# A change to a kernel

A Trainium2 kernel in Tile. Each change is traced through the code before it is run; then its result is given, and at the end why.

## The inputs

From the reference program:

~~~python
D_MODEL = 2048
BATCH = 1
SEQ = 1024
DEPTH = 1
A_HEADS = 8
A_HEAD_DIM = 128
A_WIDTH = A_HEADS * A_HEAD_DIM
CONV_WIDTH = 4
CHUNK_A = 64
B_GROUPS = 8
B_GROUP_DIM = 128
B_WIDTH = B_GROUPS * B_GROUP_DIM
CHUNK_B = 128
MIX_WIDTH = A_WIDTH + B_WIDTH
IN_SIZES = (3 * A_WIDTH, A_WIDTH, A_HEADS, A_HEADS, B_WIDTH, B_WIDTH, B_WIDTH)
IN_WIDTH = int(sum(IN_SIZES))
IN_SPLITS = tuple(int(s) for s in np.cumsum(IN_SIZES)[:-1])
EPS = 1e-6
kernel_name = "hymba_style_gdn_gmlp_hybrid"
_first_inputs = setup_inputs
_narrow_inputs = setup_inputs
~~~

The reference program's inputs, by name, type and shape:

~~~text
x: float32 [1, 1024, 2048]
norm_w: float32 [1, 2048]
w_in: float32 [1, 2048, 7184]
conv_w: float32 [1, 4, 3072]
a_log: float32 [1, 8]
dt_bias: float32 [1, 8]
head_norm_w: float32 [1, 128]
sgu_ln_w: float32 [1, 1024]
sgu_ln_b: float32 [1, 1024]
w_spatial: float32 [1, 8, 128, 128]
b_spatial: float32 [1, 8, 128]
w_out: float32 [1, 2048, 2048]
final_norm_w: float32 [2048]
~~~

## The kernel

This version passes the check below. Parts that the changes do not touch are left out, as marked.

~~~python
from contextlib import ExitStack
import concourse.bass as bass
import concourse.tile as tile
from concourse import mybir
from concourse.masks import make_identity
from concourse._compat import with_exitstack
F32 = mybir.dt.float32
F32R = mybir.dt.float32r
I32 = mybir.dt.int32
AF = mybir.ActivationFunctionType
ALU = mybir.AluOpType
AX = mybir.AxisListType
PSUM = bass.MemoryType.PSUM
DRAM = bass.MemoryType.DRAM
P = 128
DM = 2048
SEQ = 1024
T = 512
NHALF = SEQ // T
KT = DM // P
NT = T // P
H = 8
NG = 8
EPS = 1e-6
WARM = 8
@with_exitstack
def kernel_body(ctx, tc, x_tok, x_t, w_in, w_v0, w_vb, w_out, conv_w, norm_w, a_log, dt_bias,
                       hn_w, sgu_w, sgu_b, wsp_t, b_sp, fn_w, out):
    nc = tc.nc
    pool = lambda name, **kw: ctx.enter_context(tc.tile_pool(name=name, **kw))
    cst = pool("cst", bufs=1)
# ... lines 32 to 34 left out
    wk = pool("wk", bufs=2)
    sm = pool("sm", bufs=2)
    dr = pool("dr", bufs=2, space=DRAM)
    ps = pool("ps", bufs=1, space=PSUM)
    def proj_bank(name):
        return ps.tile([P, T], F32, tag="proj", bufs=3, name=name)
    def gen_bank(name):
        return ps.tile([P, T], F32, tag="gen", bufs=2, name=name)
    def bc(ap, shape):
        return ap.broadcast_to(shape)
    first = cst.tile([P, 1], F32, name="first")
    nc.vector.memset(first, 0.0)
    nc.scalar.copy(first, first)
    nw = cst.tile([P, KT], F32, name="nw")
    nc.scalar.dma_start(nw, norm_w)
    ident = cst.tile([P, P], F32, name="ident")
    make_identity(nc, ident)
    ones = cst.tile([P, P], F32, name="ones")
    nc.gpsimd.memset(ones, 1.0)
    bones = cst.tile([P, P], F32, name="bones")
    nc.gpsimd.memset(bones, 0.0)
    for c in range(2):
        nc.gpsimd.memset(bones[c * 64:(c + 1) * 64, c * 64:(c + 1) * 64], 1.0)
    tri = cst.tile([P, P], F32, name="tri")
    nc.gpsimd.affine_select(out=tri, in_=bones, compare_op=ALU.is_ge, fill=0.0, base=0,
                            pattern=[[1, P]], channel_multiplier=-1)
    up = cst.tile([P, 64], F32, name="up")
    nc.vector.tensor_copy(up[0:64, :], tri[0:64, 0:64])
    nc.vector.tensor_copy(up[64:128, :], tri[64:128, 64:128])
    cw = cst.tile([P, 24, 4], F32, name="cw")
    hnw = cst.tile([P, 1], F32, name="hnw")
    lnw = cst.tile([P, NG], F32, name="lnw")
    lnb = cst.tile([P, NG], F32, name="lnb")
    dtb = cst.tile([P, H], F32, name="dtb")
    ealog = cst.tile([P, H], F32, name="ealog")
    wmt = cst.tile([P, NG, P], F32, name="wmt")
    brow = cst.tile([P, NG, P], F32, name="brow")
    def conv_constants():
        nc.sync.dma_start(cw, conv_w)
        nc.sync.dma_start(dtb, dt_bias.partition_broadcast(P))
        nc.sync.dma_start(ealog, a_log.partition_broadcast(P))
    def late_constants():
        nc.sync.dma_start(hnw, hn_w)
        nc.sync.dma_start(lnw, sgu_w)
        nc.sync.dma_start(lnb, sgu_b)
        nc.sync.dma_start(wmt, wsp_t)
        nc.gpsimd.affine_select(out=wmt, in_=wmt, compare_op=ALU.is_ge, fill=0.0, base=0,
                                pattern=[[0, NG], [1, P]], channel_multiplier=-1)
        nc.sync.dma_start(brow, b_sp.partition_broadcast(P))
    warm = gen_bank("warm")
    for _ in range(WARM):
        nc.tensor.matmul(warm[:, 0:P], ones, ones, start=True, stop=True)
    state = cst.tile([P, H, P], F32, name="state")
    nc.gpsimd.memset(state, 0.0)
    tails = cst.tile([P, 24, 3], F32, name="tails")
    rstd = cst.tile([P, NHALF * NT], F32, name="rstd")
    tt = cst.tile([P, 2 * NT, P], F32, name="tt")
    nc.gpsimd.memset(tt, 0.0)
    mix_d = [dr.tile([2 * H, P, T], F32, name=f"mix_d{i}", bufs=1) for i in range(NHALF)]
    def rsqrt_(out_, a, shape, name):
        t_ = sm.tile(shape, F32, tag="rs_t", name=f"rst_{name}")
        m = sm.tile(shape, F32, tag="rs_m", name=f"rsm_{name}")
        nc.vector.tensor_scalar(out_.bitcast(I32), a.bitcast(I32), -0.5, 1597463007.0, op0=ALU.mult, op1=ALU.add)
        nc.vector.tensor_scalar(m, a, -0.5, None, op0=ALU.mult)
        for _ in range(3):
            nc.vector.tensor_tensor(t_, out_, out_, op=ALU.mult)
            nc.vector.tensor_tensor(t_, t_, m, op=ALU.mult)
            nc.vector.scalar_tensor_tensor(out_, t_, 1.5, out_, op0=ALU.add, op1=ALU.mult)
    def split(hi, lo, src):
        nc.scalar.copy(hi, src)
        nc.vector.tensor_tensor(lo, src, hi.bitcast(F32), op=ALU.subtract)
    xsq = {}
    def x_load(hf, k):
        tags = (("cv", 3), ("ut", 2), ("gae", 3), ("kd", 3), ("pc", 4)) + ((), (("bv", 2), ("kc", 2)))[hf == 0]
        tag, bufs = tags[k % len(tags)]
        xr = wk.tile([P, T], F32, tag=tag, bufs=bufs, name=f"xr{hf}_{k}")
        nc.sync.dma_start(xr, x_t[hf, :, k, :])
        xh = act.tile([P, T], F32R, tag="ah", name=f"xh{hf}_{k}")
        xl = act.tile([P, T], F32R, tag="al", name=f"xl{hf}_{k}")
        nc.scalar.activation(xh, xr, AF.Copy, scale=nw[:, k:k + 1])
        nc.vector.scalar_tensor_tensor(xl, xr, nw[:, k:k + 1], xh.bitcast(F32), op0=ALU.mult, op1=ALU.subtract)
        def squares():
            i = k % 2
            if k < 2:
                xsq[hf, i] = wk.tile([P, T], F32, tag="wq", bufs=2, name=f"xsq{hf}_{i}")
                nc.scalar.activation(xsq[hf, i], xr, AF.Square)
            else:
                nc.scalar.activation(xr, xr, AF.Square)
                (nc.vector, nc.gpsimd)[i].tensor_tensor(xsq[hf, i], xsq[hf, i], xr, op=ALU.add)
        return (xh, xl), squares
    def x_rstd(hf):
        nc.vector.tensor_tensor(xsq[hf, 0], xsq[hf, 0], xsq[hf, 1], op=ALU.add)
        yield W_RSTD
        sp = gen_bank(f"xs{hf}")
        for t in range(NT):
            nc.tensor.matmul(sp[:, t:t + 1], xsq[hf, 0][:, t * P:(t + 1) * P], ones[:, 0:1], start=True, stop=True)
        ms = sm.tile([P, NT], F32, tag="ms", name=f"ms{hf}")
        nc.vector.tensor_scalar(ms, sp[:, 0:NT], 1.0 / DM, EPS, op0=ALU.mult, op1=ALU.add)
        rsqrt_(rstd[:, hf * NT:(hf + 1) * NT], ms, [P, NT], f"x{hf}")
    def x_rows(hf):
        dg = wk.tile([P, NT, P], F32, tag="egr", bufs=1, name=f"dg{hf}")
        nc.vector.tensor_tensor(dg, bc(ident.unsqueeze(1), [P, NT, P]),
                                bc(rstd[:, hf * NT:(hf + 1) * NT].unsqueeze(2), [P, NT, P]), op=ALU.mult)
        rp = gen_bank(f"rp{hf}")
        nc.tensor.matmul(rp, ones, dg.rearrange("p t i -> p (t i)"), start=True, stop=True)
        rb = wk.tile([P, T], F32, tag="rb", bufs=1, name=f"rb{hf}")
        nc.scalar.copy(rb, rp)
        return rb
    def w_chunk(src, shape, name, keep=None):
        raw = wp.tile(shape, F32, tag="wr", bufs=3, name=f"wr{name}")
        nc.sync.dma_start(raw, src)
        hi, lo = keep or (wp.tile(shape, F32R, tag="wh", name=f"wh{name}"), wp.tile(shape, F32R, tag="wl", name=f"wl{name}"))
        split(hi, lo, raw)
        return hi, lo
    tasks = []
    def spawn(gen):
        n = next(gen, None)
        if n is not None:
            tasks.append([n, gen])
    def tick():
        for t_ in list(tasks):
            t_[0] -= 1
            if t_[0] <= 0:
                n = next(t_[1], None)
                if n is None:
                    tasks.remove(t_)
                else:
                    t_[0] = n
# ... lines 163 to 176 left out
    KH = 4
    V0 = 256 + 2 * H
    def w_tile(hf, ct, q):
        return w_chunk(w_in[ct, :, q * KH:(q + 1) * KH, :], [P, KH, P], f"{hf}_{ct}_{q}")
    def mm_k(acc, w, xs, k):
        hi, lo = w
        xh, xl = xs[k]
        kk, last = k % KH, k == KT - 1
        nc.tensor.matmul(acc, hi[:, kk, :], xh, start=(k == 0), stop=False)
        nc.tensor.matmul(acc, hi[:, kk, :], xl, start=False, stop=(last and lo is None))
        if lo is not None:
            nc.tensor.matmul(acc, lo[:, kk, :], xh, start=False, stop=last)
    def mm_chunk(acc, w, xs, q):
        for k in range(q * KH, (q + 1) * KH):
            mm_k(acc, w, xs, k)
            if k % 2 == 1 and k < KT - 1:
                tick()
    def project(hf, ct, xs, done):
        st = {}
        for q in range(KT // KH):
            def mm(w, q=q):
                if q == 0:
                    st["acc"] = proj_bank(f"acc{hf}_{ct}")
                mm_chunk(st["acc"], w, xs, q)
                if q == KT // KH - 1:
                    done(st["acc"])
                    tick()
            yield (lambda q=q: w_tile(hf, ct, q)), mm
    def first_tiles(hf, xs, env, done):
        accs, sqs = [], []
        for q in range(KT // 2):
            def prep(q=q):
                ks = slice(2 * q, 2 * q + 2)
                raw = wp.tile([P, 2, 2, P], F32, tag="wr", bufs=3, name=f"wrf{hf}_{q}")
                hi = wp.tile([P, 2, 2, P], F32R, tag="wh", name=f"whf{hf}_{q}")
                lo = wp.tile([P, 2, 2, P], F32R, tag="wl", name=f"wlf{hf}_{q}")
                sqs_, sqs[:] = list(sqs), []
                for i in range(2):
                    x, sq = x_load(hf, 2 * q + i)
                    xs.append(x)
                    sqs.append(sq)
                    nc.sync.dma_start(raw[:, i], w_in[(H, 0)[i], :, ks, :])
                    split(hi[:, i], lo[:, i], raw[:, i])
                vb = w_chunk(w_v0[q], [P, 2, V0], f"v0{hf}_{q}")
                for sq in sqs_ + (sqs if q == KT // 2 - 1 else []):
                    sq()
                if hf == 0 and q == 5:
                    conv_constants()
                return hi, lo, vb
            def mm(ws, q=q):
                hi, lo, (vh, vl) = ws
                if q == 0:
                    accs.extend(proj_bank(f"first{hf}_{i}") for i in range(3))
                    accs.extend(ps.tile([P, T], F32, tag="p1", bufs=2, name=f"first{hf}_{i}") for i in (3, 4))
                    accs.append(ps.tile([P, T], F32, tag="ds", bufs=1, name=f"first{hf}_5"))
# ... lines 232 to 251 left out
    def vsl(vn, t, c0, c1):
        return vn[c0 // T][:, t, c0 % T:c0 % T + c1 - c0]
    def task_gates(hf, accs, env, gt):
        ab = sm.tile([P, 2 * H, NT], F32, tag="ab", bufs=1, name=f"abv{hf}")
        for t in range(NT):
            nc.scalar.activation(ab[:, :, t], accs[t][:, 256:V0], AF.Copy, scale=rstd[:, hf * NT + t:hf * NT + t + 1])
        env["vn"] = [big.tile([P, NT, T], F32, tag="b8", name=f"vn{hf}_0")]
        env["st"] = sm.tile([P, NT, 4, 6], F32, tag="bst", bufs=1, name=f"bst{hf}")
        S8 = [P, H, NT]
        g8 = lambda nm: sm.tile(S8, F32, tag=f"g_{nm}", bufs=1, name=f"g{hf}_{nm}")
        fl = lambda ap: ap.rearrange("p h t -> p (h t)")
        beta, y, e, u, sp, d = g8("beta"), g8("y"), g8("e"), g8("u"), g8("sp"), g8("d")
# ... lines 264 to 266 left out
        nc.vector.tensor_scalar(beta, beta, 1.0, None, op0=ALU.add)
# ... lines 268 to 282 left out
        nc.vector.tensor_tensor(g, sp, bc(ealog.unsqueeze(2), S8), op=ALU.mult)
        nc.vector.tensor_scalar(g, g, -1.0, None, op0=ALU.mult)
        for t in range(NT):
            v = vsl(env["vn"], t, 0, 256)
            nc.scalar.copy(v, accs[t][:, 0:256])
            nc.vector.bn_stats(env["st"][:, t, 0, :], v)
        yield W_GATES
        gp = gen_bank(f"gp{hf}")
        gh = sm.tile([P, 2, 32], F32, tag="gh", bufs=1, name=f"gh{hf}")
        nc.vector.tensor_tensor(gh, bc(fl(g).unsqueeze(1), [P, 2, 32]), bc(bones[:, ::64].unsqueeze(2), [P, 2, 32]),
                                op=ALU.mult)
        nc.tensor.matmul(gp[:, 0:32], tri, fl(g), start=True, stop=True)
        nc.tensor.matmul(gp[:, 32:64], bones, fl(g), start=True, stop=True)
        nc.tensor.matmul(gp[:, 64:128], ones, gh.rearrange("p c k -> p (c k)"), start=True, stop=True)
        gc = sm.tile([P, 32], F32, tag="gs", bufs=1, name=f"gs{hf}")
        nc.scalar.copy(gc, gp[:, 0:32])
        eg, ekd = g8("eg"), g8("ekd")
        gam = sm.tile([P, 2, H, NT], F32, tag="gam", bufs=1, name=f"gam{hf}")
        nc.scalar.activation(fl(eg), gc, AF.Exp)
        nc.vector.tensor_tensor(fl(ekd), gp[:, 32:64], gc, op=ALU.subtract)
        nc.scalar.activation(ekd, ekd, AF.Exp)
        nc.scalar.activation(gam.rearrange("p c h t -> p c (h t)"), gp[:, 64:128].rearrange("p (c k) -> p c k", c=2), AF.Exp)
        yield 2
        gt.update(beta=beta, eg=eg, ekd=ekd, gam=gam)
        rp = gen_bank(f"gr{hf}")
        nc.tensor.transpose(out=rp[0:32, 0:P], in_=gc, identity=ident)
        nc.tensor.transpose(out=rp[0:32, P:2 * P], in_=fl(eg), identity=ident)
        rs = wk.tile([32, 2, P], F32, tag="tn", bufs=1, name=f"grs{hf}")
        nc.scalar.copy(rs, rp[0:32, 0:2 * P].rearrange("p (a c) -> p a c", a=2))
        gcd = dr.tile([2, H * NT, 64], F32, tag="gcd", name=f"gcd{hf}")
        egd = dr.tile([H, NT * P], F32, tag="egd", name=f"egd{hf}")
        nc.gpsimd.dma_start(gcd.rearrange("c a i -> a c i"), rs[:, 0, :].rearrange("p (c i) -> p c i", c=2))
        nc.gpsimd.dma_start(egd.rearrange("h (t i) -> (h t) i", i=P), rs[:, 1, :])
        em = big.tile([P, H * NT, 64], F32, tag="b8", name=f"em{hf}")
        for c in range(2):
            nc.gpsimd.dma_start(em[c * 64:(c + 1) * 64], gcd[c].partition_broadcast(64))
        yield 3
        for q in range(4):
            e4 = em[:, q * 8:(q + 1) * 8, :]
            nc.gpsimd.tensor_tensor(e4, e4, bc(gc[:, q * 8:(q + 1) * 8].unsqueeze(2), [P, 8, 64]), op=ALU.subtract)
            nc.vector.tensor_scalar(e4, e4, 0.0, None, op0=ALU.min)
            nc.scalar.activation(e4, e4, AF.Exp)
            nc.gpsimd.tensor_tensor(e4, e4, bc(up.unsqueeze(1), [P, 8, 64]), op=ALU.mult)
        gt.update(em=em, egd=egd)
    def scaled(acc, rb, name):
        a = wk.tile([P, T], F32, tag="pc", bufs=4, name=f"pc{name}")
        nc.vector.tensor_tensor(a, acc, rb, op=ALU.mult)
        return a
    def conv(hf, ct, acc, rb):
        acc = scaled(acc, rb, f"{hf}_{ct}")
        cv = wk.tile([P, T], F32, tag="cv", bufs=3, name=f"cv{hf}_{ct}")
        nc.scalar.activation(cv, acc, AF.Copy, scale=cw[:, ct, 3:4])
        for s in range(1, 4):
            w = cw[:, ct, 3 - s:4 - s]
            nc.vector.scalar_tensor_tensor(cv[:, s:], acc[:, :T - s], w, cv[:, s:], op0=ALU.mult, op1=ALU.add)
            if hf:
                nc.vector.scalar_tensor_tensor(cv[:, 0:s], tails[:, ct, 3 - s:3], w, cv[:, 0:s],
# ... lines 340 to 343 left out
    def swap(dst, src, y, name, eng, natural=False):
        yv = y if natural else y.rearrange("p (r t c) -> p t r c", t=NT, c=32)
        nc.vector.transpose(yv, src if natural else src.rearrange("p (t r c) -> p t r c", t=NT, c=32))
        d = dr.tile([4, 32, 4, P], F32, tag="swap", bufs=4, name=f"swap{name}")
        for b in range(4):
            yb = y[b * 32:(b + 1) * 32]
            if natural:
                eng.dma_start(d.rearrange("r p t (b c) -> b p t r c", c=32)[b], yb.rearrange("p (t r c) -> p t r c", t=NT, c=32))
            else:
                eng.dma_start(d[:, :, b, :].rearrange("r p f -> p r f"), yb.rearrange("p (r f) -> p r f", f=P))
        eng.dma_start(dst, d.rearrange("r p b f -> (r p) (b f)"))
        return dst if natural else dst.rearrange("p (b t c) -> p t b c", t=NT, c=32)
    def squares(z, name, bufs):
        s4 = sm.tile([P, NT], F32, tag=f"ss{bufs}", bufs=bufs, name=f"ss{name}")
        sq = wk.tile([P, 4, 32], F32, tag="sq", bufs=1, name=f"sq{name}")
        for t in range(NT):
            nc.scalar.activation(sq, z[:, t], AF.Square, accum_out=s4[:, t:t + 1])
        return s4
    W_SWO = 16
    W_SO0 = 4
    W_CONV = 7
    W_SWAP = 7
    W_SW0 = 4
    W_RSTD = 1
    RS = 4
    W_FIRST = 6
    W_DMA1 = 2
    W_DMA2 = 18
    W_GATES = 12
    W_LN = 12
    def task_k(hf, h, st, pr, acc):
        gt, hh = st["gt"], h % 2
        hd = pr["hd"][hh]
        cv, y = conv(hf, H + h, acc, st["rb"])
        k = pr["kq"][:, hh, 0, :]
        nc.scalar.activation(k, cv, AF.Silu)
        yield W_SW0
        z = swap(y, k, y, f"k{hf}_{h}", nc.sync)
        yield W_SWAP
        a = squares(z, f"k{hf}_{h}", 2)
        while "ekd" not in gt:
            yield 1
        rk = sm.tile([P, NT], F32, tag="rk", bufs=4, name=f"rk{hf}_{h}")
        cb = pr["c"][:, hh, :]
        ce = sm.tile([P, NT], F32, tag="ce", name=f"ce{hf}_{h}")
        nc.vector.tensor_scalar(a, a, EPS, None, op0=ALU.add)
        rsqrt_(ce, a, [P, NT], f"k{hf}_{h}")
        nc.vector.tensor_tensor(rk, ce, gt["beta"][:, h, :], op=ALU.mult)
        nc.vector.tensor_tensor(cb, rk, ce, op=ALU.mult)
        nc.vector.tensor_tensor(ce, cb, gt["eg"][:, h, :], op=ALU.mult)
        kc = wk.tile([P, NT, P], F32, tag="kc", name=f"kc{hf}_{h}")
        kd = wk.tile([P, NT, P], F32, tag="kd", bufs=3, name=f"kd{hf}_{h}")
        S4 = [P, NT, 4, 32]
        nc.gpsimd.tensor_tensor(kc.rearrange("p t (b c) -> p t b c", c=32), z, bc(ce.unsqueeze(2).unsqueeze(3), S4), op=ALU.mult)
        nc.vector.tensor_tensor(kd.rearrange("p t (b c) -> p t b c", c=32), z,
                                bc(gt["ekd"][:, h, :].unsqueeze(2).unsqueeze(3), S4), op=ALU.mult)
        hd.update(rk=rk, kc=kc, kd=kd)
    def task_q(hf, h, st, pr, acc):
        gt, hh = st["gt"], h % 2
        hd = pr["hd"][hh]
        cv, y = conv(hf, h, acc, st["rb"])
        kq = pr["kq"][:, hh]
        nc.scalar.activation(kq[:, 1, :], cv, AF.Silu)
        yield W_SW0
        z = swap(y, kq[:, 1, :], y, f"q{hf}_{h}", nc.sync)
        yield W_CONV + (W_FIRST if h == 0 else 0)
        while "em" not in gt or "kd" not in hd:
            yield 1
        egr = wk.tile([P, T], F32, tag="egr", bufs=1, name=f"egr{hf}_{h}")
        nc.gpsimd.dma_start(egr, gt["egd"][h, :].partition_broadcast(P))
        wq = wk.tile([P, NT, 4, 64], F32, tag="wq", bufs=2, name=f"wq{hf}_{h}")
        nc.gpsimd.tensor_tensor(wq[:, :, 1:3, :], kq[:, 1, :].rearrange("p (t c i) -> p t c i", c=2, i=64),
                                egr.rearrange("p (t c i) -> p t c i", c=2, i=64), op=ALU.mult)
        yield 1
        ga = gen_bank(f"ga{hf}_{h}").rearrange("p (t i) -> p t i", i=P)
        for t in range(NT):
            for c in range(2):
                cs = slice((2 * t + c) * 64, (2 * t + c + 1) * 64)
                nc.tensor.matmul(ga[c * 64:(c + 1) * 64, t, :], kq[:, 0, cs], kq[:, :, cs], start=True, stop=True)
        gl = wk.tile([P, NT, 64], F32, tag="gl", bufs=3, name=f"gl{hf}_{h}")
        em = gt["em"][:, h * NT:(h + 1) * NT, :]
        nc.vector.tensor_tensor(gl, ga[:, :, 0:64], em, op=ALU.mult)
        nc.sync.dma_start(pr["ld"][hh].rearrange("t p i -> p t i"), gl)
        gae = wk.tile([P, NT, P], F32, tag="gae", bufs=3, name=f"gae{hf}_{h}")
        for c in range(2):
            r = slice(c * 64, (c + 1) * 64)
            nc.gpsimd.memset(gae[r, :, (1 - c) * 64:(2 - c) * 64], 0.0)
            nc.vector.tensor_tensor(gae[r, :, r], ga[r, :, 64:128], em[r], op=ALU.mult)
        hd.update(gl=gl, gae=gae, wq=wq)
        hd["ssq"] = squares(z, f"q{hf}_{h}", 4)
        if hh == 1:
            spawn(task_pair(hf, h // 2, st, pr))
    def task_v(hf, h, st, pr, acc):
        hd = pr["hd"][h % 2]
        cv, y = conv(hf, 2 * H + h, acc, st["rb"])
        nc.scalar.activation(cv, cv, AF.Silu)
        yield W_SW0
        z = swap(y, cv, y, f"v{hf}_{h}", nc.sync)
        yield W_SWAP
        while "rk" not in hd:
            yield 1
        bv = wk.tile([P, NT, P], F32, tag="bv", name=f"bv{hf}_{h}")
        nc.gpsimd.tensor_tensor(bv.rearrange("p t (b c) -> p t b c", c=32), z, bc(hd["rk"].unsqueeze(2).unsqueeze(3), [P, NT, 4, 32]),
                                op=ALU.mult)
        hd["bv"] = bv
    def task_z(hf, h, st, pr, acc):
        acc = scaled(acc, st["rb"], f"z{hf}_{h}")
        z = wk.tile([P, T], F32, tag="z", bufs=2, name=f"z{hf}_{h}")
        nc.scalar.activation(z, acc, AF.Silu)
        pr["hd"][h % 2]["z"] = z
        return
        yield
    def task_pair(hf, p, st, pr):
        gt, heads = st["gt"], pr["hd"]
        nc.sync.dma_start(pr["cd"].rearrange("h t p -> p h t"), pr["c"])
        ld, cd, xd = pr["ld"], pr["cd"], pr["xd"]
        fs = big.tile([32, 2, 32, 32], F32, tag="b8", name=f"fs{hf}_{p}")
        lu, xu = fs[:, 0], fs[:, 1]
        cu = wk.tile([32, 32], F32, tag="cu", bufs=1, name=f"cu{hf}_{p}")
        ldv = ld.rearrange("h t (c s j) (z i) -> s z (h t c) j i", c=2, s=2, z=2)
        cdv = cd.rearrange("h t (c s j) -> s (h t c) j", c=2, s=2)
        for s in range(2):
            nc.gpsimd.dma_start(lu[s * 16:(s + 1) * 16], ldv[s, s])
            nc.gpsimd.dma_start(cu[s * 16:(s + 1) * 16], cdv[s])
        nc.gpsimd.memset(xu, 0.0)
        nc.gpsimd.memset(xu.rearrange("u i j -> u (i j)")[:, ::33], 1.0)
        tmp = wk.tile([32, 256], F32, tag="fst", bufs=1, name=f"fst{hf}_{p}")
        yield W_DMA1
        nc.vector.tensor_tensor(lu, lu, bc(cu.unsqueeze(1), [32, 32, 32]), op=ALU.mult)
        for k in range(31):
            n, m = 31 - k, k + 1
            tv = tmp[:, 0:n * m].rearrange("u (i j) -> u i j", j=m)
            nc.vector.tensor_tensor(tv, bc(lu[:, k, k + 1:].unsqueeze(2), [32, n, m]),
                                    bc(xu[:, k:k + 1, 0:m], [32, n, m]), op=ALU.mult)
            nc.vector.tensor_tensor(xu[:, k + 1:, 0:m], xu[:, k + 1:, 0:m], tv, op=ALU.subtract)
            yield 1
        xdv = xd.rearrange("h t (c s j) i -> s (h t c) (j i)", c=2, s=2)
        for s in range(2):
            nc.sync.dma_start(xdv[s], xu[s * 16:(s + 1) * 16].rearrange("u i j -> u (i j)"))
        tn = wk.tile([P, 2 * NT, 32], F32, tag="tn", bufs=1, name=f"tn{hf}_{p}")
        nc.sync.dma_start(tn, xd.rearrange("h t p i -> p (h t) i"))
        yield W_DMA2
        for q in range(0, P, 32):
            nc.vector.transpose(tt[q:q + 32, :, q:q + 32], tn[q:q + 32])
        nc.vector.tensor_scalar(pr["c"], pr["c"], -1.0, None, op0=ALU.mult)
        cv = pr["c"].rearrange("p h t -> p (h t)")
        yp = gen_bank(f"yp{hf}_{p}")[:, 0:256].rearrange("p (a i) -> p a i", i=32)
        ys = wk.tile([P, 2 * NT, 32], F32, tag="ys", bufs=1, name=f"ys{hf}_{p}")
        for c in range(2):
            a, b = c * 64, c * 64 + 32
            for u in range(2 * NT):
                nc.tensor.matmul(yp[b:b + 32, u, :], heads[u // NT]["gl"][a:a + 32, u % NT, 32:64], tn[a:a + 32, u, :],
                                 start=True, stop=True, tile_position=(a, b))
        for c in range(2):
            b = c * 64 + 32
            nc.vector.tensor_tensor(ys[b:b + 32], yp[b:b + 32], bc(cv[b:b + 32].unsqueeze(2), [32, 2 * NT, 32]),
                                    op=ALU.mult)
        yield 1
        for c in range(2):
            a, b = c * 64, c * 64 + 32
            for u in range(2 * NT):
                nc.tensor.matmul(yp[a:a + 32, u, :], ys[b:b + 32, u, :], tt[b:b + 32, u, b:b + 32],
                                 start=True, stop=True, tile_position=(b, a))
        for c in range(2):
            a, b = c * 64, c * 64 + 32
            nc.vector.tensor_copy(tt[a:a + 32, :, b:b + 32], yp[a:a + 32])
        yield 1
        while not all("bv" in hd for hd in heads):
            yield 1
        for h2, hd in enumerate(heads):
# ... lines 514 to 517 left out
                nc.tensor.matmul(upp[:, t, :], tt[:, u0 + t, :], hd["bv"][:, t, :], start=True, stop=True)
            ut = wk.tile([P, NT, P], F32, tag="ut", bufs=2, name=f"ut{nm}")
            nc.scalar.copy(ut, upp)
            wpp = gen_bank(f"wp{nm}").rearrange("p (t d) -> p t d", d=P)
            for t in range(NT):
                nc.tensor.matmul(wpp[:, t, :], hd["kc"][:, t, :], tt[:, u0 + t, :], start=True, stop=True)
            nc.vector.tensor_copy(hd["wq"][:, :, 0::3, :], wpp.rearrange("p t (c i) -> p t c i", i=64))
            hd["ut"] = ut
            hd["o"] = wk.tile([P, NT, P], F32, tag="o", bufs=2, name=f"o{nm}")
            yield 1
        def read(h2, n):
            t, c, hd = n // 2, n % 2, heads[h2]
            ra = slice(c * 64, (c + 1) * 64)
            pp = ps.tile([P, P], F32, tag="p1", bufs=2, name=f"p1_{hf}_{p}_{h2}_{n}")
            nc.tensor.matmul(pp, hd["wq"].rearrange("p t a i -> p t (a i)")[:, t, c * P:(c + 1) * P], state[:, 2 * p + h2, :],
                   start=True, stop=True)
            nc.vector.tensor_tensor(hd["ut"][ra, t, :], hd["ut"][ra, t, :], pp[ra, :], op=ALU.subtract)
            nc.scalar.copy(hd["o"][ra, t, :], pp[(1 - c) * 64:(2 - c) * 64, :])
        def write(h2, n):
            t, c, hd = n // 2, n % 2, heads[h2]
            ra = slice(c * 64, (c + 1) * 64)
            S, v = state[:, 2 * p + h2, :], hd["ut"][ra, t, :]
            ds = ps.tile([P, P], F32, tag="ds", bufs=1, name=f"ds_{hf}_{p}_{h2}_{n}")
            nc.tensor.matmul(ds, hd["kd"][ra, t, :], v, start=True, stop=True)
            nc.vector.scalar_tensor_tensor(S, S, gt["gam"][:, c, 2 * p + h2, t:t + 1], ds, op0=ALU.mult, op1=ALU.add)
        read(0, 0)
        yield 1
# ... lines 545 to 552 left out
        for h2, hd in enumerate(heads):
# ... lines 554 to 556 left out
                nc.tensor.matmul(at[:, t, :], hd["gae"][:, t, :], hd["ut"][:, t, :], start=True, stop=True)
            nc.vector.tensor_tensor(o, o, at, op=ALU.add)
            so = sm.tile([P, NT], F32, tag="so", name=f"so{nm}")
            ro = sm.tile([P, NT], F32, tag="ro", name=f"ro{nm}")
            for t in range(NT):
                sq = wk.tile([P, P], F32, tag="sq", bufs=1, name=f"so{nm}_{t}")
# ... lines 563 to 569 left out
            y = hd["ut"].rearrange("p t d -> p (t d)")
            hd["ot"] = swap(y, o.rearrange("p t d -> p (t d)"), y, f"o{nm}", nc.gpsimd, True)
            yield 1
        yield W_SWO
        while not all("z" in hd for hd in heads):
            yield 1
        for h2, hd in enumerate(heads):
            nm = f"{hf}_{p}_{h2}"
            mx = hd["o"].rearrange("p t d -> p (t d)")
            nc.vector.scalar_tensor_tensor(mx, hd["ot"], hnw[:, 0:1], hd["z"], op0=ALU.mult, op1=ALU.mult)
            nc.sync.dma_start(mix_d[hf][2 * p + h2], mx)
    def new_pair(hf, p):
        return dict(kq=big.tile([P, 2, 2, T], F32, tag="b8", name=f"kq{hf}_{p}"),
                    c=sm.tile([P, 2, NT], F32, tag="cc", name=f"cc{hf}_{p}"),
                    ld=dr.tile([2, NT, P, 64], F32, tag="ld", name=f"ld{hf}_{p}"),
                    cd=dr.tile([2, NT, P], F32, tag="cd", name=f"cd{hf}_{p}"),
                    xd=dr.tile([2, NT, P, 32], F32, tag="xd", name=f"xd{hf}_{p}"),
                    hd=[{}, {}])
    def group_a(hf, xs, st):
        pr = [None]
        def first_done(accs):
            if hf == 0:
                late_constants()
            st["gt"] = {}
            st["rb"] = x_rows(hf)
            spawn(task_gates(hf, accs[2:6], st, st["gt"]))
            pr[0] = new_pair(hf, 0)
            spawn(task_k(hf, 0, st, pr[0], accs[0]))
            spawn(task_q(hf, 0, st, pr[0], accs[1]))
        yield from first_tiles(hf, xs, st, first_done)
        for p in range(H // 2):
            def new(p=p):
                pr[0] = new_pair(hf, p)
            jobs = [(H, task_k, 0), (0, task_q, 0), (H, task_k, 1), (0, task_q, 1), (2 * H, task_v, 0), (2 * H, task_v, 1),
                    (3 * H, task_z, 0), (3 * H, task_z, 1)]
            for ct, task, i in jobs[2 if p == 0 else 0:]:
                def done(acc, ct=ct, task=task, h=2 * p + i, first=(i == 0 and ct == H)):
                    if first:
                        new()
                    spawn(task(hf, h, st, pr[0], acc))
                yield from project(hf, ct + 2 * p + i, xs, done)
    def brow_prep():
        for q in range(2):
            rw = gen_bank(f"rw{q}")
            nc.tensor.matmul(rw, ones, wmt[:, q * 4:(q + 1) * 4, :].rearrange("p g t -> p (g t)"), start=True, stop=True)
            for g4 in range(4):
                g = q * 4 + g4
                nc.vector.scalar_tensor_tensor(brow[:, g, :], rw[:, g4 * P:(g4 + 1) * P], lnb[:, g:g + 1], brow[:, g, :],
                                               op0=ALU.mult, op1=ALU.add)
    def task_ln(hf, vn, stt, sb):
        mv = sm.tile([P, NT, 2], F32, tag="mv", name=f"mv{hf}")
        rv = sm.tile([P, NT], F32, tag="rv", name=f"rv{hf}")
        va = sm.tile([P, NT], F32, tag="va", name=f"va{hf}")
# ... lines 623 to 640 left out
    def spatial(hf, vn, sb, g):
        sp = gen_bank(f"sp{hf}_{g}").rearrange("p (t i) -> p t i", i=P)
        for t in range(NT):
            nc.tensor.matmul(sp[:, t, :], vsl(vn, t, g * P, (g + 1) * P), wmt[:, g, :], start=True, stop=True)
        s1 = wk.tile([P, NT, P], F32, tag="ut", bufs=2, name=f"s1{hf}_{g}")
        nc.vector.scalar_tensor_tensor(s1, sp, lnw[:, g:g + 1], bc(brow[:, g, :].unsqueeze(1), [P, NT, P]),
                                       op0=ALU.mult, op1=ALU.add)
        s1f = s1.rearrange("p t i -> p (t i)")
        nc.gpsimd.tensor_tensor(s1f, s1f, sb["rb"], op=ALU.mult)
        sb[g] = s1f
    def task_u(hf, g, sb, acc):
        while g not in sb:
            yield 1
        nc.vector.tensor_tensor(sb[g], sb[g], acc, op=ALU.mult)
    def task_zb(hf, g, vn, sb, acc):
        za = scaled(acc, sb["rb"], f"zb{hf}_{g}")
        z = wk.tile([P, T], F32, tag="z", bufs=2, name=f"zb{hf}_{g}")
        nc.scalar.activation(z, za, AF.Silu)
        mx = wk.tile([P, T], F32, tag="kc", bufs=2, name=f"mb{hf}_{g}")
        nc.vector.tensor_tensor(mx, sb[g], z, op=ALU.mult)
        nc.sync.dma_start(mix_d[hf][H + g], mx)
        yield 1
        if g + 2 < NG:
            spatial(hf, vn, sb, g + 2)
    def group_b(hf, xs, st):
        env, sb = {}, {}
        for blk in range(1, 4):
            for k2 in range(KT // 2):
                def mm(w, blk=blk, k2=k2):
                    hi, lo = w
                    if blk == 1 and k2 == 0:
                        sb["rb"] = st["rb"]
                        env["vn"] = st["vn"] + [big.tile([P, NT, T], F32, tag="b8", name=f"vn{hf}_1")]
# ... lines 674 to 697 left out
    def task_out(hf, cb, acc, env, ts):
        for t in ts:
            h, ss, st = env["h"][t], env["ss"][:, t, :], env["st"][:, t, :]
            xr = wk.tile([P, T], F32, tag="z", bufs=2, name=f"xres{hf}_{cb}_{t}")
# ... lines 702 to 704 left out
            sq = wk.tile([P, T], F32, tag="o", bufs=2, name=f"sqh{hf}_{cb}_{t}")
# ... lines 706 to 711 left out
            if cb == 3:
# ... lines 713 to 721 left out
                for q in (0, 2, 1, 3):
# ... lines 723 to 725 left out
                    elif q == 2:
                        nc.vector.tensor_scalar(h[:, cs], h[:, cs], y, None, op0=ALU.mult)
                    else:
                        nc.vector.scalar_tensor_tensor(h[:, cs], h[:, cs], y, env["fw"][q], op0=ALU.mult, op1=ALU.mult)
                    if len(ts) == 1:
                        nc.sync.dma_start(out[r0:r0 + P, cs], h[:, cs])
                    elif q % 2:
                        c2 = slice((q - 1) * T, (q + 1) * T)
                        nc.sync.dma_start(out[r0:r0 + P, c2], h[:, c2])
    def out_phase(hf):
        env = {"mx": [], "w": {}}
        end = hf == NHALF - 1
        spare = [("kd", 3), ("gae", 3), ("ut", 2), ("pc", 4), ("cv", 3), ("wq", 2), ("egr", 1), ("bv", 2), ("rb", 1),
                 ("kc", 2)]
        spare = [tb for tb in spare for _ in range(tb[1])]
        def keep(k):
            if k >= KT - 4 or k == 0:
                return None
            return [wk.tile([P, 1, T], F32R, tag=tag, bufs=bufs, name=f"wk{i}_{k}")
                    for i, (tag, bufs) in enumerate(spare[2 * k - 2:2 * k])]
        def prep(cb, k, late):
            if late:
                return env["w"][k]
            w = w_chunk(w_out[cb, k], [P, 1, T], f"o{hf}_{cb}_{k}", keep(k) if end and cb == 3 else None)
            env["w"][k] = w
            if cb == 0:
                mr = wk.tile([P, T], F32, tag="cv", bufs=3, name=f"mr{hf}_{k}")
                nc.scalar.dma_start(mr, mix_d[hf][k])
                mh = act.tile([P, T], F32R, tag="ah", name=f"mh{hf}_{k}")
                ml = act.tile([P, T], F32R, tag="al", name=f"ml{hf}_{k}")
                split(mh, ml, mr)
                env["mx"].append((mh, ml))
            return w
        def mm(w, cb, k, late, k1):
            hi, lo = w
            if cb == 0 and k == 0:
                env["h"] = [big.tile([P, DM], F32, tag="b8", name=f"h{hf}_{t}") for t in range(NT)]
                env["ss"] = sm.tile([P, NT, 4], F32, tag="ssh", bufs=1, name=f"ssh{hf}")
                env["st"] = sm.tile([P, NT, 5], F32, tag="sth", bufs=1, name=f"sth{hf}")
                env["fw"] = []
                for c in range(4):
                    f = wk.tile([P, T], F32, tag=("bv", "bv", "kc", "kc")[c], bufs=2, name=f"fw{hf}_{c}")
                    nc.gpsimd.dma_start(f, fn_w[c * T:(c + 1) * T].partition_broadcast(P))
                    env["fw"].append(f)
            if k == 0:
                if cb % 2 == 0:
                    acc = [proj_bank(f"oa{hf}_{cb}_{t}") for t in range(3)]
                else:
                    acc = [ps.tile([P, T], F32, tag="p1", bufs=2, name=f"oa{hf}_{cb}_{t}") for t in range(2)]
                    acc += [ps.tile([P, T], F32, tag="ds", bufs=1, name=f"oa{hf}_{cb}_2")]
                env["acc"] = acc + [gen_bank(f"oa{hf}_{cb}_3")]
            acc = env["acc"]
            mh, ml = env["mx"][k]
            ts = (NT - 1,) if late else range(NT - 1) if end and cb == 3 and k else range(NT)
            for t in ts:
                tsl = slice(t * P, (t + 1) * P)
                nc.tensor.matmul(acc[t], mh[:, tsl], hi[:, 0, :], start=(k == 0), stop=False)
                nc.tensor.matmul(acc[t], mh[:, tsl], lo[:, 0, :], start=False, stop=False)
# ... lines 784 to 786 left out
            if k == k1:
                spawn(task_out(hf, cb, acc, env, ts))
            tick()
        def chunk(cb, k, late=False, k1=KT - 1):
            return (lambda: prep(cb, k, late)), (lambda w: mm(w, cb, k, late, k1))
        for cb in range(4):
            for k in range(KT):
                yield chunk(cb, k)
        if end:
            for k in reversed(range(1, KT)):
                yield chunk(3, k, True, 1)
    def program():
        for hf in range(NHALF):
            xs, st = [], {}
            yield from group_a(hf, xs, st)
            if hf == 0:
                brow_prep()
            yield from group_b(hf, xs, st)
            yield from out_phase(hf)
# ... lines 806 to 832 left out
def kernel(**inputs):
    import concourse.bacc as bacc
    from concourse.bass_utils import run_bass_kernel_spmd
    arrays = layout(**inputs)
    nc = bacc.Bacc("TRN2", target_bir_lowering=False, num_devices=1)
    args = [nc.dram_tensor(n, a.shape, mybir.dt.from_np(a.dtype), kind="ExternalInput").ap() for n, a in arrays.items()]
    out = nc.dram_tensor("out", (SEQ, DM), F32, kind="ExternalOutput").ap()
    with tile.TileContext(nc) as tc:
        kernel_body(tc, *args, out)
    r = run_bass_kernel_spmd(nc, [arrays], core_ids=[0])
    return r.results[0]["out"].reshape(1, SEQ, DM)
~~~

## The check

Each version is built for the chip and then run in the instruction-level simulator with its race detector on. The run must end, and the outputs must be finite and agree with the reference within bounds. A version can fail by a data race, a semaphore race, a deadlock, NaN or inf, wrong values, a read of memory that it has not written, or a refusal by the build. The simulator fills memory that was never written with NaN and refuses most reads of bytes that still belong to an earlier tile. Tile gives a tile its slot at its first write; tiles of one tag take their slots in the order in which the code first writes them, while other ready work may be reordered; a deadlock over slots is found when the kernel is built.

## Change 1, to the kernel above

~~~diff
--- before.py
+++ after.py
@@ -58,9 +58,10 @@
     tri = cst.tile([P, P], F32, name="tri")
     nc.gpsimd.affine_select(out=tri, in_=bones, compare_op=ALU.is_ge, fill=0.0, base=0,
                             pattern=[[1, P]], channel_multiplier=-1)
-    up = cst.tile([P, 64], F32, name="up")
-    nc.vector.tensor_copy(up[0:64, :], tri[0:64, 0:64])
-    nc.vector.tensor_copy(up[64:128, :], tri[64:128, 64:128])
+    cap = cst.tile([P, 64], F32, name="cap")
+    for c in range(2):
+        r = slice(c * 64, (c + 1) * 64)
+        nc.vector.tensor_scalar(cap[r, :], tri[r, r], -1.0, 1e30, op0=ALU.add, op1=ALU.mult)
     cw = cst.tile([P, 24, 4], F32, name="cw")
     hnw = cst.tile([P, 1], F32, name="hnw")
     lnw = cst.tile([P, NG], F32, name="lnw")
@@ -86,6 +87,10 @@
         nc.tensor.matmul(warm[:, 0:P], ones, ones, start=True, stop=True)
     state = cst.tile([P, H, P], F32, name="state")
     nc.gpsimd.memset(state, 0.0)
+    vz = [[cst.tile([P, P], F32, name=f"vz{i}_{c}") for c in range(2)] for i in range(2)]
+    for i in range(2):
+        for c in range(2):
+            nc.gpsimd.memset(vz[i][c], 0.0)
     tails = cst.tile([P, 24, 3], F32, name="tails")
     rstd = cst.tile([P, NHALF * NT], F32, name="rstd")
     tt = cst.tile([P, 2 * NT, P], F32, name="tt")
@@ -132,7 +137,7 @@
         nc.vector.tensor_scalar(ms, sp[:, 0:NT], 1.0 / DM, EPS, op0=ALU.mult, op1=ALU.add)
         rsqrt_(rstd[:, hf * NT:(hf + 1) * NT], ms, [P, NT], f"x{hf}")
     def x_rows(hf):
-        dg = wk.tile([P, NT, P], F32, tag="egr", bufs=1, name=f"dg{hf}")
+        dg = wk.tile([P, NT, P], F32, tag="o", bufs=2, name=f"dg{hf}")
         nc.vector.tensor_tensor(dg, bc(ident.unsqueeze(1), [P, NT, P]),
                                 bc(rstd[:, hf * NT:(hf + 1) * NT].unsqueeze(2), [P, NT, P]), op=ALU.mult)
         rp = gen_bank(f"rp{hf}")
@@ -296,23 +301,22 @@
         nc.tensor.matmul(gp[:, 64:128], ones, gh.rearrange("p c k -> p (c k)"), start=True, stop=True)
         gc = sm.tile([P, 32], F32, tag="gs", bufs=1, name=f"gs{hf}")
         nc.scalar.copy(gc, gp[:, 0:32])
-        eg, ekd = g8("eg"), g8("ekd")
+        eg, egs, ekd = g8("eg"), g8("egs"), g8("ekd")
         gam = sm.tile([P, 2, H, NT], F32, tag="gam", bufs=1, name=f"gam{hf}")
         nc.scalar.activation(fl(eg), gc, AF.Exp)
+        for c in range(2):
+            nc.scalar.activation(fl(egs)[(1 - c) * 64:(2 - c) * 64], gc[c * 64:(c + 1) * 64], AF.Exp)
         nc.vector.tensor_tensor(fl(ekd), gp[:, 32:64], gc, op=ALU.subtract)
         nc.scalar.activation(ekd, ekd, AF.Exp)
         nc.scalar.activation(gam.rearrange("p c h t -> p c (h t)"), gp[:, 64:128].rearrange("p (c k) -> p c k", c=2), AF.Exp)
         yield 2
-        gt.update(beta=beta, eg=eg, ekd=ekd, gam=gam)
+        gt.update(beta=beta, eg=eg, egs=egs, ekd=ekd, gam=gam)
         rp = gen_bank(f"gr{hf}")
         nc.tensor.transpose(out=rp[0:32, 0:P], in_=gc, identity=ident)
-        nc.tensor.transpose(out=rp[0:32, P:2 * P], in_=fl(eg), identity=ident)
-        rs = wk.tile([32, 2, P], F32, tag="tn", bufs=1, name=f"grs{hf}")
-        nc.scalar.copy(rs, rp[0:32, 0:2 * P].rearrange("p (a c) -> p a c", a=2))
+        rs = wk.tile([32, P], F32, tag="tn", bufs=1, name=f"grs{hf}")
+        nc.scalar.copy(rs, rp[0:32, 0:P])
         gcd = dr.tile([2, H * NT, 64], F32, tag="gcd", name=f"gcd{hf}")
-        egd = dr.tile([H, NT * P], F32, tag="egd", name=f"egd{hf}")
-        nc.gpsimd.dma_start(gcd.rearrange("c a i -> a c i"), rs[:, 0, :].rearrange("p (c i) -> p c i", c=2))
-        nc.gpsimd.dma_start(egd.rearrange("h (t i) -> (h t) i", i=P), rs[:, 1, :])
+        nc.gpsimd.dma_start(gcd.rearrange("c a i -> a c i"), rs.rearrange("p (c i) -> p c i", c=2))
         em = big.tile([P, H * NT, 64], F32, tag="b8", name=f"em{hf}")
         for c in range(2):
             nc.gpsimd.dma_start(em[c * 64:(c + 1) * 64], gcd[c].partition_broadcast(64))
@@ -320,10 +324,9 @@
         for q in range(4):
             e4 = em[:, q * 8:(q + 1) * 8, :]
             nc.gpsimd.tensor_tensor(e4, e4, bc(gc[:, q * 8:(q + 1) * 8].unsqueeze(2), [P, 8, 64]), op=ALU.subtract)
-            nc.vector.tensor_scalar(e4, e4, 0.0, None, op0=ALU.min)
+            nc.vector.tensor_tensor(e4, e4, bc(cap.unsqueeze(1), [P, 8, 64]), op=ALU.min)
             nc.scalar.activation(e4, e4, AF.Exp)
-            nc.gpsimd.tensor_tensor(e4, e4, bc(up.unsqueeze(1), [P, 8, 64]), op=ALU.mult)
-        gt.update(em=em, egd=egd)
+        gt.update(em=em)
     def scaled(acc, rb, name):
         a = wk.tile([P, T], F32, tag="pc", bufs=4, name=f"pc{name}")
         nc.vector.tensor_tensor(a, acc, rb, op=ALU.mult)
@@ -367,7 +370,7 @@
     W_RSTD = 1
     RS = 4
     W_FIRST = 6
-    W_DMA1 = 2
+    W_DMA1 = 6
     W_DMA2 = 18
     W_GATES = 12
     W_LN = 12
@@ -383,21 +386,22 @@
         a = squares(z, f"k{hf}_{h}", 2)
         while "ekd" not in gt:
             yield 1
-        rk = sm.tile([P, NT], F32, tag="rk", bufs=4, name=f"rk{hf}_{h}")
-        cb = pr["c"][:, hh, :]
+        nk = sm.tile([P, NT], F32, tag="rk", bufs=4, name=f"nk{hf}_{h}")
+        cb = sm.tile([P, NT], F32, tag="cc", bufs=4, name=f"cc{hf}_{h}")
         ce = sm.tile([P, NT], F32, tag="ce", name=f"ce{hf}_{h}")
         nc.vector.tensor_scalar(a, a, EPS, None, op0=ALU.add)
         rsqrt_(ce, a, [P, NT], f"k{hf}_{h}")
-        nc.vector.tensor_tensor(rk, ce, gt["beta"][:, h, :], op=ALU.mult)
-        nc.vector.tensor_tensor(cb, rk, ce, op=ALU.mult)
-        nc.vector.tensor_tensor(ce, cb, gt["eg"][:, h, :], op=ALU.mult)
+        nc.vector.tensor_tensor(nk, ce, a, op=ALU.mult)
+        nc.vector.tensor_tensor(cb, ce, ce, op=ALU.mult)
+        nc.vector.tensor_tensor(cb, cb, gt["beta"][:, h, :], op=ALU.mult)
+        nc.vector.tensor_tensor(ce, cb, gt["ekd"][:, h, :], op=ALU.mult)
         kc = wk.tile([P, NT, P], F32, tag="kc", name=f"kc{hf}_{h}")
         kd = wk.tile([P, NT, P], F32, tag="kd", bufs=3, name=f"kd{hf}_{h}")
         S4 = [P, NT, 4, 32]
-        nc.gpsimd.tensor_tensor(kc.rearrange("p t (b c) -> p t b c", c=32), z, bc(ce.unsqueeze(2).unsqueeze(3), S4), op=ALU.mult)
-        nc.vector.tensor_tensor(kd.rearrange("p t (b c) -> p t b c", c=32), z,
-                                bc(gt["ekd"][:, h, :].unsqueeze(2).unsqueeze(3), S4), op=ALU.mult)
-        hd.update(rk=rk, kc=kc, kd=kd)
+        nc.gpsimd.tensor_tensor(kc.rearrange("p t (b c) -> p t b c", c=32), z,
+                                bc(gt["eg"][:, h, :].unsqueeze(2).unsqueeze(3), S4), op=ALU.mult)
+        nc.vector.tensor_tensor(kd.rearrange("p t (b c) -> p t b c", c=32), z, bc(ce.unsqueeze(2).unsqueeze(3), S4), op=ALU.mult)
+        hd.update(nk=nk, c=cb, kc=kc, kd=kd)
     def task_q(hf, h, st, pr, acc):
         gt, hh = st["gt"], h % 2
         hd = pr["hd"][hh]
@@ -409,11 +413,10 @@
         yield W_CONV + (W_FIRST if h == 0 else 0)
         while "em" not in gt or "kd" not in hd:
             yield 1
-        egr = wk.tile([P, T], F32, tag="egr", bufs=1, name=f"egr{hf}_{h}")
-        nc.gpsimd.dma_start(egr, gt["egd"][h, :].partition_broadcast(P))
+        em = gt["em"][:, h * NT:(h + 1) * NT, :]
+        nc.gpsimd.tensor_tensor(em, em, bc(hd["c"].unsqueeze(2), [P, NT, 64]), op=ALU.mult)
         wq = wk.tile([P, NT, 4, 64], F32, tag="wq", bufs=2, name=f"wq{hf}_{h}")
-        nc.gpsimd.tensor_tensor(wq[:, :, 1:3, :], kq[:, 1, :].rearrange("p (t c i) -> p t c i", c=2, i=64),
-                                egr.rearrange("p (t c i) -> p t c i", c=2, i=64), op=ALU.mult)
+        nc.gpsimd.tensor_copy(wq[:, :, 1:3, :], kq[:, 1, :].rearrange("p (t c i) -> p t c i", c=2, i=64))
         yield 1
         ga = gen_bank(f"ga{hf}_{h}").rearrange("p (t i) -> p t i", i=P)
         for t in range(NT):
@@ -421,7 +424,6 @@
                 cs = slice((2 * t + c) * 64, (2 * t + c + 1) * 64)
                 nc.tensor.matmul(ga[c * 64:(c + 1) * 64, t, :], kq[:, 0, cs], kq[:, :, cs], start=True, stop=True)
         gl = wk.tile([P, NT, 64], F32, tag="gl", bufs=3, name=f"gl{hf}_{h}")
-        em = gt["em"][:, h * NT:(h + 1) * NT, :]
         nc.vector.tensor_tensor(gl, ga[:, :, 0:64], em, op=ALU.mult)
         nc.sync.dma_start(pr["ld"][hh].rearrange("t p i -> p t i"), gl)
         gae = wk.tile([P, NT, P], F32, tag="gae", bufs=3, name=f"gae{hf}_{h}")
@@ -440,10 +442,10 @@
         yield W_SW0
         z = swap(y, cv, y, f"v{hf}_{h}", nc.sync)
         yield W_SWAP
-        while "rk" not in hd:
+        while "nk" not in hd:
             yield 1
         bv = wk.tile([P, NT, P], F32, tag="bv", name=f"bv{hf}_{h}")
-        nc.gpsimd.tensor_tensor(bv.rearrange("p t (b c) -> p t b c", c=32), z, bc(hd["rk"].unsqueeze(2).unsqueeze(3), [P, NT, 4, 32]),
+        nc.gpsimd.tensor_tensor(bv.rearrange("p t (b c) -> p t b c", c=32), z, bc(hd["nk"].unsqueeze(2).unsqueeze(3), [P, NT, 4, 32]),
                                 op=ALU.mult)
         hd["bv"] = bv
     def task_z(hf, h, st, pr, acc):
@@ -455,21 +457,16 @@
         yield
     def task_pair(hf, p, st, pr):
         gt, heads = st["gt"], pr["hd"]
-        nc.sync.dma_start(pr["cd"].rearrange("h t p -> p h t"), pr["c"])
-        ld, cd, xd = pr["ld"], pr["cd"], pr["xd"]
+        ld, xd = pr["ld"], pr["xd"]
         fs = big.tile([32, 2, 32, 32], F32, tag="b8", name=f"fs{hf}_{p}")
         lu, xu = fs[:, 0], fs[:, 1]
-        cu = wk.tile([32, 32], F32, tag="cu", bufs=1, name=f"cu{hf}_{p}")
         ldv = ld.rearrange("h t (c s j) (z i) -> s z (h t c) j i", c=2, s=2, z=2)
-        cdv = cd.rearrange("h t (c s j) -> s (h t c) j", c=2, s=2)
         for s in range(2):
             nc.gpsimd.dma_start(lu[s * 16:(s + 1) * 16], ldv[s, s])
-            nc.gpsimd.dma_start(cu[s * 16:(s + 1) * 16], cdv[s])
         nc.gpsimd.memset(xu, 0.0)
         nc.gpsimd.memset(xu.rearrange("u i j -> u (i j)")[:, ::33], 1.0)
         tmp = wk.tile([32, 256], F32, tag="fst", bufs=1, name=f"fst{hf}_{p}")
         yield W_DMA1
-        nc.vector.tensor_tensor(lu, lu, bc(cu.unsqueeze(1), [32, 32, 32]), op=ALU.mult)
         for k in range(31):
             n, m = 31 - k, k + 1
             tv = tmp[:, 0:n * m].rearrange("u (i j) -> u i j", j=m)
@@ -485,8 +482,6 @@
         yield W_DMA2
         for q in range(0, P, 32):
             nc.vector.transpose(tt[q:q + 32, :, q:q + 32], tn[q:q + 32])
-        nc.vector.tensor_scalar(pr["c"], pr["c"], -1.0, None, op0=ALU.mult)
-        cv = pr["c"].rearrange("p h t -> p (h t)")
         yp = gen_bank(f"yp{hf}_{p}")[:, 0:256].rearrange("p (a i) -> p a i", i=32)
         ys = wk.tile([P, 2 * NT, 32], F32, tag="ys", bufs=1, name=f"ys{hf}_{p}")
         for c in range(2):
@@ -496,8 +491,7 @@
                                  start=True, stop=True, tile_position=(a, b))
         for c in range(2):
             b = c * 64 + 32
-            nc.vector.tensor_tensor(ys[b:b + 32], yp[b:b + 32], bc(cv[b:b + 32].unsqueeze(2), [32, 2 * NT, 32]),
-                                    op=ALU.mult)
+            nc.scalar.activation(ys[b:b + 32], yp[b:b + 32], AF.Copy, scale=-1.0)
         yield 1
         for c in range(2):
             a, b = c * 64, c * 64 + 32
@@ -531,14 +525,15 @@
             pp = ps.tile([P, P], F32, tag="p1", bufs=2, name=f"p1_{hf}_{p}_{h2}_{n}")
             nc.tensor.matmul(pp, hd["wq"].rearrange("p t a i -> p t (a i)")[:, t, c * P:(c + 1) * P], state[:, 2 * p + h2, :],
                    start=True, stop=True)
-            nc.vector.tensor_tensor(hd["ut"][ra, t, :], hd["ut"][ra, t, :], pp[ra, :], op=ALU.subtract)
-            nc.scalar.copy(hd["o"][ra, t, :], pp[(1 - c) * 64:(2 - c) * 64, :])
+            rq, h = slice((1 - c) * 64, (2 - c) * 64), 2 * p + h2
+            nc.vector.tensor_tensor(vz[h2][c][ra, :], hd["ut"][ra, t, :], pp[ra, :], op=ALU.subtract)
+            nc.scalar.activation(hd["o"][ra, t, :], pp[rq, :], AF.Copy, scale=gt["egs"][rq, h, t:t + 1])
+            nc.scalar.copy(hd["ut"][ra, t, :], vz[h2][c][ra, :])
         def write(h2, n):
             t, c, hd = n // 2, n % 2, heads[h2]
-            ra = slice(c * 64, (c + 1) * 64)
-            S, v = state[:, 2 * p + h2, :], hd["ut"][ra, t, :]
+            S = state[:, 2 * p + h2, :]
             ds = ps.tile([P, P], F32, tag="ds", bufs=1, name=f"ds_{hf}_{p}_{h2}_{n}")
-            nc.tensor.matmul(ds, hd["kd"][ra, t, :], v, start=True, stop=True)
+            nc.tensor.matmul(ds, hd["kd"][:, t, :], vz[h2][c], start=True, stop=True)
             nc.vector.scalar_tensor_tensor(S, S, gt["gam"][:, c, 2 * p + h2, t:t + 1], ds, op0=ALU.mult, op1=ALU.add)
         read(0, 0)
         yield 1
@@ -580,9 +575,7 @@
             nc.sync.dma_start(mix_d[hf][2 * p + h2], mx)
     def new_pair(hf, p):
         return dict(kq=big.tile([P, 2, 2, T], F32, tag="b8", name=f"kq{hf}_{p}"),
-                    c=sm.tile([P, 2, NT], F32, tag="cc", name=f"cc{hf}_{p}"),
                     ld=dr.tile([2, NT, P, 64], F32, tag="ld", name=f"ld{hf}_{p}"),
-                    cd=dr.tile([2, NT, P], F32, tag="cd", name=f"cd{hf}_{p}"),
                     xd=dr.tile([2, NT, P, 32], F32, tag="xd", name=f"xd{hf}_{p}"),
                     hd=[{}, {}])
     def group_a(hf, xs, st):
@@ -735,14 +728,13 @@
     def out_phase(hf):
         env = {"mx": [], "w": {}}
         end = hf == NHALF - 1
-        spare = [("kd", 3), ("gae", 3), ("ut", 2), ("pc", 4), ("cv", 3), ("wq", 2), ("egr", 1), ("bv", 2), ("rb", 1),
-                 ("kc", 2)]
+        spare = [("kd", 3), ("gae", 3), ("ut", 2), ("pc", 4), ("cv", 3), ("wq", 2), ("bv", 2), ("rb", 1)]
         spare = [tb for tb in spare for _ in range(tb[1])]
         def keep(k):
-            if k >= KT - 4 or k == 0:
+            if k >= KT - 4 or k < 2:
                 return None
             return [wk.tile([P, 1, T], F32R, tag=tag, bufs=bufs, name=f"wk{i}_{k}")
-                    for i, (tag, bufs) in enumerate(spare[2 * k - 2:2 * k])]
+                    for i, (tag, bufs) in enumerate(spare[2 * k - 4:2 * k - 2])]
         def prep(cb, k, late):
             if late:
                 return env["w"][k]
@@ -776,7 +768,7 @@
                 env["acc"] = acc + [gen_bank(f"oa{hf}_{cb}_3")]
             acc = env["acc"]
             mh, ml = env["mx"][k]
-            ts = (NT - 1,) if late else range(NT - 1) if end and cb == 3 and k else range(NT)
+            ts = (NT - 1,) if late else range(NT - 1) if end and cb == 3 and k > 1 else range(NT)
             for t in ts:
                 tsl = slice(t * P, (t + 1) * P)
                 nc.tensor.matmul(acc[t], mh[:, tsl], hi[:, 0, :], start=(k == 0), stop=False)
@@ -793,8 +785,8 @@
             for k in range(KT):
                 yield chunk(cb, k)
         if end:
-            for k in reversed(range(1, KT)):
-                yield chunk(3, k, True, 1)
+            for k in reversed(range(2, KT)):
+                yield chunk(3, k, True, 2)
     def program():
         for hf in range(NHALF):
             xs, st = [], {}
~~~

### Trace

1. Hunks in order.
- `up` becomes `cap` = (tri - 1) * 1e30, [P, 64].
- Four new `vz` [P, P] tiles in `cst`, zeroed on gpsimd.
- `dg` moves from tag `egr` to tag `o` (bufs 2).
- `egs` is added, `egd` is dropped, and `rs` shrinks to [32, P].
- The mask becomes a `min` with `cap`.
- `W_DMA1` goes from 2 to 6.
- task_k: `rk` becomes `nk`, `cb` is its own tile (tag `cc`, bufs 4), and the scales of kc and kd change.
- task_q: `em` is multiplied by `hd["c"]`, and q is copied unscaled into wq.
- task_v uses `nk`. task_pair loses `cu`, `cd` and the c factors; `ys` is a Copy with scale -1.
- read/write go through `vz` and `egs`.
- new_pair loses `c` and `cd`.
- out_phase: `spare`, `keep`, `ts` and the late range change.

2. `cap`. Is the mask equal? tri = 1 gives 0, so min(e, 0) as before. tri = 0 gives -1e30, finite in fp32, and exp gives 0. Block c uses `tri[r, r]` on rows r, the same block as `up`. `bc(cap.unsqueeze(1), [P, 8, 64])` has the shape of e4. All operands are in SBUF. Equal.

3. Algebra. The old solve has u_i = ce_i beta_i v_i - c_i eg_i k_i S - sum_j c_i (k_i.k_j) D_ij u_j, with c = beta ce^2, and kd = k ekd. Put u = c w. Then w_i = v_i / ce_i - eg_i k_i S - sum_j (k_i.k_j) D_ij c_j w_j. The new code needs 1/ce on v: `nk = ce * a` with `a` already holding the sum plus EPS, so a * rsqrt(a) = sqrt(a) = 1/ce. kc = k * eg matches. kd = k * c * ekd, from `ce = cb * ekd`, matches. `rsqrt_` only reads `a`, so `a` is intact for `nk`.

4. Is c on the right index? `ga[c*64.., t, :]` has lhsT = k, so the partition is j and the free index is i. `em` partition is c*64 + j, and `hd["c"]` is [P, NT] with partition = token in tile t, broadcast over the 64 free elements. So c_j lands on partition j. Both gl (`ga * em`) and gae (`ga * em[r]`) carry it, as L and the output need. The multiply covers `h*NT:(h+1)*NT` once per head, so no head is scaled twice. The wait `"kd" not in hd` precedes it, and `c` is put into hd in the same update as kd.

5. The substitution: k = 0 uses n = 31, m = 1; k = 15 uses n = 16, m = 16, 256 elements, the size of `tmp`; k = 30 uses n = 1, m = 31. Only `lu[:, k, k+1:]` is read, so the diagonal is irrelevant. lu[j, i] now holds c_j already; the removed multiply supplied c_i. The off-diagonal block: yp at rows b = sum_j gl[j, i] tn[j, x], needing a factor -1 only. ScalarE may read PSUM and write SBUF, with 32 partitions from 32 or 96. `ys` keeps the same rows. Consistent.

6. q scaling. wq slots 0, 3 hold w and 1, 2 hold q. For n = 0 (c = 0) lhsT is slots 0, 1: pp rows 0-63 are w, rows 64-127 are q. `rq` = 64:128, and `egs[64:128]` = exp(gc[0:64]), the factors of chunk 0. For n = 7, c = 1, t = 3: slots 2, 3, rows 0-63 are q, egs[0:64] = exp(gc[64:128]). Right. egs is written in two halves covering all 128 rows and enters gt before any pair. Its last reader sits beside that of `gam`, also bufs 1.

7. `vz`. Is the full-K matmul right? kd[:, t, :] is fully written. vz[h2][c] has rows ra from read and the other half zero from the memset; no later write touches those rows. The product equals the 64-row one. Within a head, write n needs vz of n, and read n+1 uses the other c. The exact loop is left out (lines 545 to 552), but state forces read n, write n, read n+1.

8. vz is shared by pairs: could two scans interleave in traced order? A projection gives 7 + 1 = 8 ticks, a pair 64. With k0's projection beginning at B, q1 is done at B+32, and the pair spawns near B+44. Then 6, 31, 18, 1, 1 and two head yields: the scan begins near B+103. The next begins near B+167. Eight steps would have to take 64 ticks to meet; RS = 4, if used per step, gives about 32. The loop body is unseen; nothing printed suggests an overlap.

9. `nc.scalar.copy(hd["ut"][ra], vz[ra])` follows the vector read of ut, and at-matmuls read ut later. Different engines, ordered by Tile's tracking. pp is read by Vector and Scalar in one bank: the same tracking serializes them.

10. Slots and W_DMA1. kc of the next pair is first written near B+83, before wpp (98 to 102 now, 94 to 98 before): it blocks in both versions, and nothing of pair p depends on it. q1's ga of the next pair comes near B+108, still after wpp. It may hold one gen bank waiting for a gae slot, freed by `at`, which has the other bank. gl (3): the fourth is near B+108, after yp at 99. The order of these is unchanged by the 4 ticks. `cc` bufs 4 with a last read in task_q outlives less than `rk`'s tag.

11. mix_d of pair 3: its write comes near B3+146, while group_b's 16 projections alone would put out_phase past B3+64+128 if they use `project` (that part is left out). The DMA read stays after the write on this estimate.

12. `dg` in tag `o`: its only readers end at the rp matmul. In half 1 the earlier `sqh` tiles belong to task_out, many first_tiles ticks before. No cycle is seen.

13. out_phase. spare counts 3+3+2+4+3+2+2+1 = 20. keep(2) takes 0:2, keep(6) takes 8:10 (pc, pc), keep(11) takes 18:20 (bv, rb). Exactly 20. k = 0 and 1 use wh/wl and run all four t, so they are released; k = 12 to 15 use wh/wl as before. Late k runs 15 down to 2, k1 = 2, so t = 3 receives every k once: 0, 1, then 15..2. The third matmul's stop line is left out (784 to 786). Do the bv slots free? fw0 and fw1 hold them; whether they are read in the last block is in left-out lines, but the old list also took both bv slots (indices 18, 19), while dropping kc only loosens the demand.

14. Space: vz adds 4 * 512 = 2048 B, egs 128 B; egr frees 2048 B, cu 128 B. These four items are even. `rs` [32, 128] with "p (c i)" gives [32, 2, 64], matching gcd. No removed name (`up`, `egd`, `cd`, `pr["c"]`, `rk`) is read in a printed line.

15. Weighing: no printed line gives a fault. The riskiest new access is the full-height matmul on the shared `vz[h2][c]`, closed by the memset and by the 64-tick spacing of pairs. Residual risk lies in the left-out scan loop and slot order. The forecast is a pass.

Verdict before the run: it passes the check (chance of passing: 84 in 100).

### Result

The version passed the check. It also gave the right result on a Trainium2 chip.

## Why change 1 passed

A near version deadlocked:

~~~text
DeadlockException: Deadlock detected!
Tile xres1_3_2_17462 (needed by I-17463, InstDMACopy from kernel.py::695) is waiting for a slot of tag 'z' of pool 'wk' (bufs=2); all of that tag's slots are held by xres1_3_0_17419, xres1_3_1_17439.
Tile wk1_11_17318 (needed by I-17322, InstTensorTensor from kernel.py::110) is waiting for a slot of tag 'kc' of pool 'wk' (bufs=2); all of that tag's slots are held by fw1_3_16166, wk0_11_17317.
If the tiles on a line above must be live at the same time, raise bufs= for their tag or give some of them another tag.
  line 833, in kernel: with tile.TileContext(nc) as tc:
~~~

From that version to this one:

~~~diff
--- before.py
+++ after.py
@@ -729,12 +729,11 @@
         env = {"mx": [], "w": {}}
         end = hf == NHALF - 1
-        spare = [("kd", 3), ("gae", 3), ("ut", 2), ("pc", 4), ("cv", 3), ("wq", 2), ("bv", 2), ("rb", 1),
-                 ("kc", 2)]
+        spare = [("kd", 3), ("gae", 3), ("ut", 2), ("pc", 4), ("cv", 3), ("wq", 2), ("bv", 2), ("rb", 1)]
         spare = [tb for tb in spare for _ in range(tb[1])]
         def keep(k):
-            if k >= KT - 4 or k == 0:
+            if k >= KT - 4 or k < 2:
                 return None
             return [wk.tile([P, 1, T], F32R, tag=tag, bufs=bufs, name=f"wk{i}_{k}")
-                    for i, (tag, bufs) in enumerate(spare[2 * k - 2:2 * k])]
+                    for i, (tag, bufs) in enumerate(spare[2 * k - 4:2 * k - 2])]
         def prep(cb, k, late):
             if late:
@@ -770,5 +769,5 @@
             acc = env["acc"]
             mh, ml = env["mx"][k]
-            ts = (NT - 1,) if late else range(NT - 1) if end and cb == 3 and k else range(NT)
+            ts = (NT - 1,) if late else range(NT - 1) if end and cb == 3 and k > 1 else range(NT)
             for t in ts:
                 tsl = slice(t * P, (t + 1) * P)
@@ -787,6 +786,6 @@
                 yield chunk(cb, k)
         if end:
-            for k in reversed(range(1, KT)):
-                yield chunk(3, k, True, 1)
+            for k in reversed(range(2, KT)):
+                yield chunk(3, k, True, 2)
     def program():
         for hf in range(NHALF):
~~~

The easiest place to break is the slots kept for the last column block of half 1. Moving `dg` off tag `egr` and dropping the `egr` broadcast removes one entry from `spare`. The old list had 23 entries and `keep` took 22, indices 0 to 21, so only one `kc` slot. The near version has 22 entries and still takes all 22, so k = 11 takes both `kc` slots.

Those slots first hold the `fw` tiles of c = 2 and 3. The message shows `wk1_11` waiting while `kc` is held by `fw1_3` and `wk0_11`. The printed `else` branch multiplies by `env["fw"][q]` after the sums of block 3. Likely cycle: `fw1_3` must stay until that scaling is done, and the scaling needs products with the waiting tile. The stalled `xres1_3_2` in tag `z` is likely part of the same stall.

This version keeps k = 2 to 11, ten pairs, from exactly 20 entries ending in `rb`, so no `kc` slot is asked for. `k > 1` makes k = 1 run all four t at once, and the late pass goes 15 down to 2 with `k1` = 2, so each k reaches t = 3 once. The deciding rule, that a tile waits until a slot of its tag is free, comes from the message.

The trace in hindsight. The forecast was right. Step 13 decided it: 20 entries, `spare[18:20]` for k = 11, and every k once for t = 3. It noted that dropping `kc` loosens the demand, but never tied `kc` to `fw1_3`.
Step 10 is false in "wpp (98 to 102 now, 94 to 98 before)": by its own counts the two wpp writes fall at B+101 and B+102, before at B+97 and B+98. Its order is unaffected.
Step 15 ranked the shared `vz` tiles riskiest; the near run points at the kept slots.
Step 8 rested on the unseen scan loop and an assumed use of RS, step 11 on a guess about group_b, step 13 partly on unseen reads of `fw`. The result settles the doubts on `vz`, `bv` and slot order for this build and run.

To carry over. When a tag is removed from a list of borrowed slots, recount which entries are taken, and check for each tag at the end of the list whether a tile in it is still read after the work that needs the borrowed slot.
